# A change to a kernel

A Trainium2 kernel in raw Bass. Each change is traced through the code before it is run; then its result is given, and at the end why.

## The inputs

From the reference program:

~~~python
D_MODEL = 1024
BATCH = 1
SEQ = 1024
DEPTH = 1
DEC_BATCH = 8
DEC_SEQ = 8
PAST_LEN = 2048
PAGE_SIZE = 128
MIX_A = 512
A_GROUPS = 4
A_GW = MIX_A // A_GROUPS
CHUNK = 128
N_HEADS = 8
N_KV = 2
HEAD_DIM = 64
GQA = N_HEADS // N_KV
MIX_B = N_HEADS * HEAD_DIM
WINDOW = 128
IN_COLS = 2 * MIX_A + (N_HEADS + 2 * N_KV) * HEAD_DIM
REL_BUCKETS = 32
REL_MAX_EXACT = REL_BUCKETS // 2
REL_MAX_DIST = 128
N_MEM = 256
MEM_HEADS = 4
MEM_HEAD_DIM = 128
MEM_INNER = MEM_HEADS * MEM_HEAD_DIM
PEER_HEADS = 8
PEER_KEYS = 128
PEER_N = PEER_KEYS * PEER_KEYS
PEER_HALF = 128
PEER_QDIM = 2 * PEER_HALF
PEER_TOPK = 16
PEER_BLOCK = 128
EPS = 1e-6
kernel_name = 'hymba_gmlp_swa_peer_step'
~~~

The reference program's inputs, by name, type and shape:

~~~text
x_prompt: float32 [1, 1024, 1024]
x_sample: float32 [8, 8, 1024]
mem_prompt: float32 [1, 256, 1024]
cache_swa_k: float32 [1, 8, 128, 2, 64]
cache_swa_v: float32 [1, 8, 128, 2, 64]
cache_mem_k: float32 [1, 8, 256, 4, 128]
cache_mem_v: float32 [1, 8, 256, 4, 128]
norm_mix_g: float32 [1, 1024]
w_in: float32 [1, 1024, 1792]
ln_v_g: float32 [1, 512]
ln_v_b: float32 [1, 512]
spatial_w: float32 [1, 4, 128, 128]
spatial_b: float32 [1, 4, 128]
attn_sinks: float32 [1, 8]
rel_bias: float32 [32, 8]
norm_a_out_g: float32 [1, 512]
norm_b_out_g: float32 [1, 512]
w_out: float32 [1, 1024, 1024]
norm_mem_g: float32 [1, 1024]
norm_memsrc_g: float32 [1, 1024]
w_mq: float32 [1, 1024, 512]
w_mk: float32 [1, 1024, 512]
w_mv: float32 [1, 1024, 512]
w_mo: float32 [1, 512, 1024]
norm_ffn_g: float32 [1, 1024]
peer_wq: float32 [1, 1024, 2048]
peer_keys: float32 [1, 8, 2, 128, 128]
peer_u: float32 [1, 16384, 1024]
peer_v: float32 [1, 16384, 1024]
norm_final_g: float32 [1024]
~~~

## The kernel

This version passes the check below. Parts that the changes do not touch are left out, as marked.

~~~python
import numpy as np
import concourse.bass as bass
from concourse import mybir
from concourse.alu_op_type import AluOpType as ALU
F32 = mybir.dt.float32
F32R = mybir.dt.float32r
U32 = mybir.dt.uint32
ACT = mybir.ActivationFunctionType
AX = mybir.AxisListType
D = 1024
DC = D // 128
SEQ, DEC_B, DEC_L = 1024, 8, 8
SAMPLE = DEC_B * DEC_L
T = SEQ + SAMPLE
NT = SEQ // 128
GRP = 4
NH, NKV, HD = 8, 2, 64
MIXC = 512
KV = NKV * HD
IN_COLS = 2 * MIXC + NH * HD + 2 * KV
Q0, K0 = 2 * MIXC, 2 * MIXC + NH * HD
WIN = 128
SKEYS = WIN + DEC_L
NMEM, MH, MD = 256, 4, 128
MW = MH * MD
PH, PK, TOPK = 8, 128, 16
HK = PH * TOPK
NEG = -1e30
GONE = -3.0e38
EPS = 1e-6
BUCKETS = 32
TOEP = 384
TG = [(0, 364), (364, 364), (728, 360)]
NG = len(TG)
NQB = 2 * PH
NB = NQB + PK
SELECT0 = NQB + 2
PICK = 6
GATE0 = SELECT0 + PICK * (NT + 1)
QUADS = T // 4
GATE1 = GATE0 + QUADS // 4
HALF = 16
QUAD = 4
NQUAD = PK // QUAD
OGRP = 2 * (NT + 1)
O_BANKS = 6
C_ID, C_FLIP, C_TRIL, C_BD, C_IOTA, C_OH, C_MASK, C_ROW = 0, 128, 256, 384, 448, 576, 960, 1344
C_W = C_ROW + SAMPLE
def width(t):
    return SAMPLE if isinstance(t, int) and t == NT else 128
def hymba_step_kernel(nc, x, mem, kTc, vc, mkTc, mvc, swa_k_old, swa_v_old, gains, rows, final, w_in, w_out,
                      wsT, wsS, sbias, sbiasS, rel, sinks, w_mq, w_mk, w_mv, w_mo, wq, keysT, u_t, v_w,
                      consts, y, swa_kp, swa_vp, mem_k, mem_v, swa_ks, swa_vs, chunk_v):
    toep_d = nc.dram_tensor("toeplitz_rows", [NH, TOEP], F32).ap()
    x3_d = nc.dram_tensor("x_before_peer", [T, D], F32).ap()
    hid_d = nc.dram_tensor("hidden_after_gelu", [PK, 128, T], F32).ap()
    gates_d = nc.dram_tensor("gates", [PK, PK, T], F32).ap()
    base0 = nc.sbuf_base
    end = nc.sbuf_usable_end
    cursor = [base0]
    def sb(name, shape, dt=F32):
        size = int(np.prod(shape[1:])) * 4
        at = (cursor[0] + 31) // 32 * 32
        cursor[0] = at + size
        assert cursor[0] <= end, (name, cursor[0] - end)
        return nc.alloc_sbuf_tensor_at(name, shape, dt, offset=at)
    cst = sb("cst", [128, C_W])
# ... lines 68 to 90 left out
    PT = sb("PT", [128, NH, 2, 128])
# ... lines 92 to 108 left out
    cursor[0] = ab
# ... lines 110 to 119 left out
    cursor[0] = ab
# ... lines 121 to 127 left out
    cursor[0] = next_w
# ... lines 129 to 136 left out
    cursor[0] = ab
    xnc = sb("xnc", [128, 2, D])
    xf = sb("xf", [128, 2, DC, 128])
    cursor[0] = common
    gs = sb("gs", [128, 2, PK, 4 * HALF])
    oneA = sb("oneA", [128, 4, 4, 128])
    oneB = sb("oneB", [128, 4, 4, 128])
    after_g = cursor[0]
    cursor[0] = common
    skey = sb("skey", [128, NT + 2, 2 * PH, PK])
    assert cursor[0] <= after_g
    cursor[0] = after_g
# ... lines 149 to 154 left out
    hid = sb("hid", [128, 2, T])
    at_sel = cursor[0]
    kys = sb("kys", [128, 2 * PH, PK])
    cursor[0] = at_sel
    selT = sb("selT", [128, 3, T])
    v16 = sb("v16", [128, 2 * PH, TOPK])
    i16 = sb("i16", [128, 2 * PH, TOPK], U32)
    top = sb("top", [128, PH, TOPK])
    pos = sb("pos", [128, PH, TOPK], U32)
    prow = sb("prow", [128, 2, HK], U32)
    i16f = sb("i16f", [128, PH, TOPK])
    sel = sb("sel", [128, 2, 3, HK])
    gsum = sb("gsum", [128, 2, PH])
    cursor[0] = common
    vr = sb("vr", [128, 2, D])
    act_in = sb("act_in", [128, 2, T])
    gate_in = sb("gate_in", [128, 2, T])
# ... lines 172 to 176 left out
    cursor[0] = after_g
# ... lines 178 to 185 left out
    cursor[0] = common
    yo = sb("yo", [128, 2, D])
    ysq = sb("ysq", [128, D])
    ps = nc.alloc_psum_tensor("ps", [128, 8, 512], F32)
    def banks(a, n):
        return ps[:, a:a + n, :].rearrange("p a b -> p (a b)")
    sems = {}
    def sem(name):
        if name not in sems:
            sems[name] = nc.alloc_semaphore(name)
        return sems[name]
    def need(e, name, value):
        if not (isinstance(value, int) and value <= 0):
            e.wait_ge(sem(name), value)
    class Chain:
        def __init__(self, e, name):
            self.e, self.name, self.base, self.k, self.off = e, name, 0, 0, 0
        def __call__(self, ins):
            self.mark(ins)
            self.wait()
        def mark(self, ins):
            ins.then_inc(sem(self.name), 1)
            self.k += 1
        def wait(self):
            self.e.wait_ge(sem(self.name), self.off + (self.base + self.k))
        def enter(self, i, start, per):
            self.base += self.k - start * per
            self.k = 0
            self.off, self.per = i * per, per
        def leave(self, end):
            assert self.k == self.per, (self.name, self.k, self.per)
            self.base += end * self.per
            self.k, self.off = 0, 0
    class Drained:
        def __init__(self, e):
            self.e = e
        def __call__(self, ins):
            self.e.drain()
        def mark(self, ins):
            pass
        def wait(self):
            self.e.drain()
    SEEN = []
    def seen(e, name):
        e.sem_inc(sem(name), 1)
        if name not in SEEN:
            SEEN.append(name)
    def wide(ap, n):
        return ap.unsqueeze(len(ap.shape)).to_broadcast([*ap.shape, n])
    CONSTS_IN = 16 * 7
    def known(t, v):
        return isinstance(t, int) and t == v
    LAST = NT
    def pe_transposes(src, dst, p, done):
        for dc in range(DC):
            i = nc.tensor.transpose(dst[:, dc * 128:dc * 128 + p], src[0:p, dc * 128:(dc + 1) * 128],
                                    ident[0:p, 0:p])
        i.then_inc(sem(done), 1)
    def mm_sum(out, pairs, done=None):
        for k, (lhsT, rhs) in enumerate(pairs):
            i = nc.tensor.matmul(out, lhsT, rhs, start=(k == 0), stop=(k == len(pairs) - 1))
        if done:
            i.then_inc(sem(done), 1)
# ... lines 249 to 377 left out
    def at(ap, t):
        return ap[:, t, :] if isinstance(t, int) else ap[:, bass.ds(t, 1), :].squeeze(1)
    def x_square(e, m, src, p, col, name):
        e.drain()
        need(e, "a_rstd", m)
        nc.scalar.activation(sq[0:p, :], src, ACT.Square, accum_out=ssq[0:p, col:col + 1]).then_inc(sem(name), 1)
    def a_act(e, t, n):
        p = width(t)
        if t is not None:
# ... lines 387 to 389 left out
            if sample:
                e.wait_ge(sem("s_st"), 1)
                for kvh in range(NKV):
                    c = slice(kvh * 256, (kvh + 1) * 256)
                    nc.scalar.activation(STm[:, c], ps[:, 4 + 2 * kvh, 0:256], ACT.Copy).then_inc(sem("s_st_sb"), 1)
                    nc.scalar.activation(STn[:, c], ps[0:DEC_L, 5 + 2 * kvh, 0:256], ACT.Copy).then_inc(sem("s_st_sb"), 1)
            e.wait_ge(sem("a_stat"), t + 1)
            for h in range(NH):
# ... lines 398 to 402 left out
            if sample:
                nc.scalar.activation(PTm[:], ps[:, 4, :], ACT.Copy).then_inc(sem("a_ptA"), 1)
            elif first:
                nc.scalar.activation(PT[:, 4:8, 1, :], ps[:, 6:8, :].rearrange("p a (h k q) -> p (a h) k q", h=2, k=2)[:, :, 1, :], ACT.Copy).then_inc(sem("a_ptA"), 1)
            else:
                nc.scalar.activation(PT[:, 4:8, :, :].rearrange("p a b c -> p (a b c)"), banks(6, 2), ACT.Copy).then_inc(sem("a_ptA"), 1)
            if sample:
                e.wait_ge(sem("s_ot"), 1)
# ... lines 411 to 443 left out
    def rsqrt_mean(ch, src, dst, mean, p, c0, c1):
        ch(nc.gpsimd.tensor_scalar(var[0:p, c0:c1], src, mean, EPS, ALU.mult, ALU.add))
        return nc.gpsimd.tensor_tensor(dst, var[0:p, c0:c1], half[0:p, 0:c1 - c0], ALU.pow)
# ... lines 447 to 465 left out
    def gained(dst, src, which, p, lo, cnt):
        return nc.vector.tensor_tensor(dst[:, lo:lo + cnt, 0:p],
                                       src.rearrange("p (c t) -> p c t", t=128)[:, lo:lo + cnt, 0:p],
                                       wide(gain[:, which, lo:lo + cnt], p), ALU.mult)
# ... lines 470 to 565 left out
    def a_pe_tail(e):
        e.wait_ge(sem("a_y_ready"), NT + 1)
        pe_transposes(yA, banks(0, 2), SAMPLE, "a_yt")
        e.wait_ge(sem("a_yT"), (NT + 1) * 2)
        for k in range(2):
            c = slice(k * 512, k * 512 + 512)
            mm_sum(ps[0:SAMPLE, 2 + k, :], [(yT[:, dc, 0:SAMPLE], wout[:, dc, c]) for dc in range(DC)], "a_out")
    def a_dve_tail(e):
        e.wait_ge(sem("a_yt"), NT + 1)
        e.wait_ge(sem("a_out"), NT * 2)
        for k in range(2):
            gained(yT, banks(0, 2), 1, SAMPLE, k * 4, 4).then_inc(sem("a_yT"), 1)
        for k in range(2):
            c = slice(k * 512, k * 512 + 512)
            e.wait_ge(sem("a_out"), NT * 2 + k + 1)
            nc.vector.tensor_tensor(xres[0:SAMPLE, NT, c], xres[0:SAMPLE, NT, c], ps[0:SAMPLE, 2 + k, :],
                                    ALU.add).then_inc(sem("a_xmid"), 1)
    def setup_pe(e):
        e.wait_ge(sem("const_in"), CONSTS_IN)
        nc.tensor.matmul(ps[0:NH, 4, 0:TOEP], relS[:, :], cst[0:BUCKETS, C_OH:C_OH + TOEP], start=True,
                         stop=True).then_inc(sem("toep_mm"), 1)
        e.wait_ge(sem("toep_moved"), 16 * 2)
        for k in range(4):
            nc.tensor.matmul(ps[:, 4 + k, :], cst[:, C_FLIP:C_FLIP + 128],
                             hank[:, 2 * k:2 * k + 2, :].rearrange("p a b -> p (a b)"),
                             start=True, stop=True).then_inc(sem("bias_mm"), 1)
        e.wait_ge(sem("bias_ready"), 4)
    def setup_dve(e):
        e.wait_ge(sem("const_in"), CONSTS_IN)
        nc.vector.memset(half[:, :], -0.5).then_inc(sem("half_ready"), 1)
        e.wait_ge(sem("toep_mm"), 1)
        nc.vector.tensor_tensor(toepS, ps[0:NH, 4, 0:TOEP], cst[0:NH, C_MASK:C_MASK + TOEP], ALU.add).then_inc(sem("toep_sb"), 1)
        for k in range(4):
            e.wait_ge(sem("bias_mm"), k + 1)
            nc.vector.tensor_copy(bias[:, 2 * k:2 * k + 2, :].rearrange("p a b -> p (a b)"), ps[:, 4 + k, :]).then_inc(sem("bias_ready"), 1)
    def ws_dve(e):
        e.wait_ge(sem("tokens_ws_in"), 16 * 4)
        nc.vector.tensor_tensor(wsTs[:], wsTs[:], cst[:, C_TRIL:C_TRIL + 128].unsqueeze(1).to_broadcast([128, GRP, 128]),
                                ALU.mult).then_inc(sem("ws_ready"), 1)
        nc.vector.tensor_tensor(wsSs[:], wsSs[:], cst[0:SAMPLE, C_BD:C_BD + SAMPLE].unsqueeze(1).to_broadcast([SAMPLE, GRP, SAMPLE]),
                                ALU.mult).then_inc(sem("ws_ready"), 1)
    def s_bias_pe(e):
        e.wait_ge(sem("bias_ready"), 4)
        e.wait_ge(sem("a_o_ready"), NT)
        e.wait_ge(sem("a_kT"), NT + 1)
        for k in range(4):
            i = nc.tensor.matmul(ps[0:SAMPLE, 4 + k, 0:2 * SKEYS].rearrange("p (h s) -> p h s", h=2),
                                 cst[0:DEC_L, C_ROW:C_ROW + SAMPLE], bias[0:DEC_L, 2 * k:2 * k + 2, 0:SKEYS],
                                 start=True, stop=True)
        i.then_inc(sem("s_bias_mm"), 1)
        e.wait_ge(sem("s_bias"), 8)
    def s_bias_dve(e):
        e.wait_ge(sem("s_bias_mm"), 1)
        for k in range(4):
            nc.vector.tensor_copy(biasS[:, 2 * k:2 * k + 2, :],
                                  ps[0:SAMPLE, 4 + k, 0:2 * SKEYS].rearrange("p (h s) -> p h s", h=2)).then_inc(sem("s_bias"), 2)
    def m_pe(e, m):
        e.wait_ge(sem("m_xn"), m + 1)
        pe_transposes(xn, banks(0, 2), 128, "m_tx")
        e.wait_ge(sem("m_xT"), (m + 1) * 2)
        e.wait_ge(sem("m_w_in"), 16 * 2)
        for k, w in enumerate((wmk, wmv)):
            mm_sum(ps[:, 2 + k, :], [(xT[:, dc, :], w[:, dc, :]) for dc in range(DC)], "m_mm")
        e.wait_ge(sem("m_kv"), (m + 1) * 2)
        for h in range(MH):
            i = nc.tensor.transpose(ps[:, 4, h * 128:(h + 1) * 128], mkv[:, m, 0, h * 128:(h + 1) * 128], ident)
        i.then_inc(sem("m_ktr"), 1)
        e.wait_ge(sem("m_kT"), m + 1)
    def m_act(e, m):
        e.wait_ge(sem("mem_in"), (m + 1) * 16)
        need(e, "m_rstd", m)
        nc.scalar.activation(sq[:], memx, ACT.Square, accum_out=ssq[:, 0:1]).then_inc(sem("m_ssq"), 1)
        for k in range(2):
            e.wait_ge(sem("m_mm"), m * 2 + k + 1)
            nc.scalar.activation(mkv[:, m, k, :], ps[:, 2 + k, :], ACT.Copy).then_inc(sem("m_kv"), 1)
        e.wait_ge(sem("m_ktr"), m + 1)
        nc.scalar.activation(mkT[:, :, m * 128:(m + 1) * 128], ps[:, 4, :].rearrange("p (h t) -> p h t", h=MH),
                             ACT.Copy).then_inc(sem("m_kT"), 1)
    def m_pool(e, ch, m):
        e.wait_ge(sem("m_ssq"), m + 1)
        need(e, "m_xn", m)
        rsqrt_mean(ch, ssq[:, 0:1], rst[:, 0:1], 1.0 / D, 128, 0, 1).then_inc(sem("m_rstd"), 1)
    def m_dve(e, m):
        e.wait_ge(sem("m_rstd"), m + 1)
        need(e, "m_tx", m)
        nc.vector.tensor_scalar(xn[:], memx, rst[:, 0:1], None, ALU.mult).then_inc(sem("m_xn"), 1)
        e.wait_ge(sem("m_tx"), m + 1)
        need(e, "m_mm", m * 2)
        for k in range(2):
            gained(xT, banks(0, 2), 3, 128, k * 4, 4).then_inc(sem("m_xT"), 1)
# ... lines 656 to 716 left out
    def b_act(e, t, n):
        p = width(t)
        sample = isinstance(t, int) and t == LAST
        if t is not None:
            if sample:
                e.wait_ge(sem("s_bst"), 1)
                nc.scalar.activation(PTb[:, :, :, 0:SAMPLE], ps[:, 6, :].rearrange("p (h m t) -> p h m t", h=MH, m=2),
                                     ACT.Copy).then_inc(sem("s_bst_sb"), 1)
            e.wait_ge(sem("b_stat"), t + 1)
            need(e, "b_pt", t)
# ... lines 727 to 735 left out
        if t is not None:
            e.wait_ge(sem("b_pt"), t + 1)
            nc.scalar.activation(PTb[:, 2:4, :, 0:p].rearrange("p a b c -> p (a b) c"),
                                 ps[:, 7, :].rearrange("p (a c) -> p a c", c=128)[:, :, 0:p], ACT.Copy).then_inc(sem("b_ptA"), 1)
        m = 0 if n is None and t is None else (None if n is None else n + 1)
        if m is not None and not (isinstance(m, int) and m > LAST):
# ... lines 742 to 744 left out
    def b_pool(e, ch, t, n):
        m = 0 if n is None and t is None else (None if n is None else n + 1)
        if m is not None and not (isinstance(m, int) and m > LAST):
            mp = width(m)
            e.wait_ge(sem("b_xssq"), m + 1)
            need(e, "b_xn", m)
            seen(e, "b_xssq_seen")
            rsqrt_mean(ch, ssq[0:mp, 0:1], rst[0:mp, 0:1], 1.0 / D, mp, 0, 1).then_inc(sem("b_rstd"), 1)
    def b_dve(e, ch, t, n):
        p = width(t)
        if n is not None:
            np_ = width(n)
            e.wait_ge(sem("b_rstd"), n + 1)
            need(e, "b_tx", n)
            nc.vector.tensor_scalar(xn[0:np_, :], at(xres, n)[0:np_, :], rst[0:np_, 0:1], None, ALU.mult).then_inc(sem("b_xn"), 1)
        if t is not None:
            e.wait_ge(sem("b_s"), t + 1)
            ch(nc.vector.tensor_reduce(mxb[0:p, 0, :], banks(4, 2)[0:p, :].rearrange("p (h s) -> p h s", h=MH), AX.X, ALU.max))
            nc.vector.tensor_scalar(mxb[0:p, 1, :], mxb[0:p, 0, :], -1.0, None, ALU.mult).then_inc(sem("b_stat"), 1)
        if n is not None:
            e.wait_ge(sem("b_tx"), n + 1)
# ... lines 766 to 768 left out
        if t is not None:
            e.wait_ge(sem("b_exp"), (t + 1) * MH)
            ch(nc.vector.reciprocal(mxb[0:p, 3, :], mxb[0:p, 2, :]))
            nc.vector.tensor_tensor(Pm[0:p, :, :], Pm[0:p, :, :], wide(mxb[0:p, 3, :], NMEM), ALU.mult).then_inc(sem("b_p"), 1)
            e.wait_ge(sem("b_pt"), t + 1)
            nc.vector.tensor_copy(PTb[:, 0:2, :, 0:p].rearrange("p a b c -> p (a b) c"),
# ... lines 775 to 777 left out
            for k in range(2):
                c = slice(k * 512, k * 512 + 512)
                e.wait_ge(sem("b_out"), t * 2 + k + 1)
                nc.vector.tensor_tensor(at(xres, t)[0:p, c], at(xres, t)[0:p, c], ps[0:p, 4 + k, :], ALU.add).then_inc(sem("b_xmid"), 1)
    def cols(t):
        return slice(t * 128, t * 128 + width(t))
    def x_act(e):
        for n in range(NT + 1):
            p = width(n)
            need(e, "c_rstd", n)
            nc.scalar.activation(sq[0:p, :], xres[0:p, n, :], ACT.Square, accum_out=ssq[0:p, 0:1]).then_inc(sem("c_xssq"), 1)
            if n >= 1:
                x_high(e, n - 1)
        x_high(e, NT)
    def x_high(e, n):
        e.wait_ge(sem("c_xf"), n + 1)
        nc.scalar.activation(xh[:, :, cols(n)], xf[:, n % 2, :, 0:width(n)], ACT.Copy).then_inc(sem("xh_ready"), 1)
    def x_pool(e, ch):
        for n in range(NT + 1):
            p = width(n)
            e.wait_ge(sem("c_xssq"), n + 1)
            need(e, "c_xn", n)
            rsqrt_mean(ch, ssq[0:p, 0:1], rst[0:p, 0:1], 1.0 / D, p, 0, 1).then_inc(sem("c_rstd"), 1)
    def x_dve(e):
        def scaled(n):
            p = width(n)
            e.wait_ge(sem("c_rstd"), n + 1)
            need(e, "c_tx", n - 1)
            nc.vector.tensor_scalar(xnc[0:p, n % 2, :], xres[0:p, n, :], rst[0:p, 0:1], None, ALU.mult).then_inc(sem("c_xn"), 1)
        e.wait_ge(sem("mem_out"), 32)
        scaled(0)
        for n in range(NT + 1):
# ... lines 810 to 819 left out
            nc.vector.tensor_tensor(xl[:, :, cols(n)], xf[:, n % 2, :, 0:p], xh[:, :, cols(n)].bitcast(F32),
                                    ALU.subtract).then_inc(sem("xl_ready"), 1)
    def x_pe(e):
        for n in range(NT + 1):
            e.wait_ge(sem("c_xn"), n + 1)
            need(e, "c_xf", n - 1)
            pe_transposes(xnc[:, n % 2, :], banks(2 * (n % 2), 2), width(n), "c_tx")
    def hidden_block(e, g, par, after=None):
        e.wait_ge(sem("u_hi"), g + 1)
        e.wait_ge(sem("u_lo"), g + 1)
        for k, (o, w) in enumerate(TG):
            need(e, "gelu", (g - 2) * NG + k + 1)
            parts = [(a[:, par, dc * 128:(dc + 1) * 128], b[:, dc, o:o + w])
                     for dc in range(DC) for a, b in ((uh, xh), (uh, xl), (ul, xh))]
            mm_sum(ps[:, 3 * par + k, 0:w], parts, "hidden")
            if after:
                after(k)
    def key_scores(e, c):
        e.wait_ge(sem("gelu"), (c + 1) * NG)
        if c == 0:
            e.wait_ge(sem("keys_in"), 16)
        for ch in range(3):
            n = 3 * c + ch
            need(e, "keys_sb", n - 1)
            for t in range(4 * ch, min(4 * ch + 4, NT + 1)):
                i = nc.tensor.matmul(ps[0:width(t), 6 + n % 2, (t % 4) * 128:(t % 4 + 1) * 128], hid[:, c % 2, cols(t)],
                                     kys[:, c, :], start=True, stop=True)
            i.then_inc(sem("keys_mm"), 1)
    def picks_transposed(e, t, par):
        p = width(t)
        e.wait_ge(sem("c_sel"), t + 1)
        if known(t, 0):
            e.wait_ge(sem("keys_sb"), 3 * NQB)
        else:
            e.wait_ge(sem("c_selT"), t)
        for k in range(3):
            i = nc.tensor.transpose(ps[:, 6, k * 128:k * 128 + p], sel[0:p, par, k, :], ident[0:p, 0:p])
        i.then_inc(sem("c_selt"), 1)
    def gate_quad(e, n, q):
        e.wait_ge(sem("c_oneB"), n + 1)
        e.wait_ge(sem("c_gated"), n + 1)
        if isinstance(n, int) and n < 2:
            e.wait_ge(sem("c_selT"), NT + 1)
        else:
            e.wait_ge(sem("c_free"), n - 1)
        for k in range(4):
            i = nc.tensor.matmul(ps[:, 6 + q % 2, k * 128:(k + 1) * 128], oneA[:, q, k, :], oneB[:, q, k, :],
                                 start=True, stop=True)
        i.then_inc(sem("c_g"), 1)
    def gated_block(e, g, par, n):
        def after(k):
            gate_quad(e, n + k, k)
            if k == 2:
                gate_quad(e, n + 3, 3)
        hidden_block(e, g, par, after)
    def h_pe(e):
        e.wait_ge(sem("xl_ready"), NT + 1)
        for g in range(SELECT0):
            hidden_block(e, g, g % 2)
            if 0 < g <= NQB:
                key_scores(e, g - 1)
        def picking(t, par):
            for j in range(PICK):
                hidden_block(e, SELECT0 + t * PICK + j, j % 2)
            picks_transposed(e, t, par)
        picking(0, 0)
        with e.Fori(1, NT - 1, 2) as t:
            picking(t, 1)
            picking(t + 1, 0)
        picking(NT - 1, 1)
        picking(NT, 0)
        def gating(t, blocks):
            for j in range(blocks):
                gated_block(e, GATE0 + t * 8 + j, j % 2, t * 32 + j * 4)
        gating(0, 8)
        with e.Fori(1, NT) as t:
            gating(t, 8)
        gating(NT, 4)
        for g in range(GATE1, NB):
            hidden_block(e, g, g % 2)
    def split_high(e, g):
        e.wait_ge(sem(f"u_in_{g % 2}"), (g // 2 + 1) * 16)
        need(e, "hidden", (g - 1) * NG)
        nc.scalar.activation(uh[:, g % 2, :], ur[:, g % 2, :], ACT.Copy).then_inc(sem("u_hi"), 1)
    def gates_kept(e, n):
        hf = n // HALF
        e.wait_ge(sem("c_g"), n + 1)
        if n % HALF == 0 and hf >= 2:
            e.wait_ge(sem(f"gates_out_{hf % 2}"), hf // 2 * 16)
        s = n % HALF * 4
        nc.scalar.activation(gs[:, hf % 2, :, s:s + 4], ps[:, 6 + n % 2, :].rearrange("p (t j) -> p j t", t=4),
                             ACT.Copy).then_inc(sem("c_free"), 1)
    def h_act(e):
        split_high(e, 0)
        split_high(e, 1)
        for g in range(NB):
            quad = (g - GATE0) * 4 if GATE0 <= g < GATE1 else None
            for k, (o, w) in enumerate(TG):
                e.wait_ge(sem("hidden"), g * NG + k + 1)
                if k == 0 and g >= 2:
                    if g - 2 < NQB:
                        e.wait_ge(sem("keys_mm"), (g - 1) * 3)
                    else:
                        e.wait_ge(sem(f"hid_out_{g % 2}"), (g - NQB) // 2 * 16)
                nc.scalar.activation(hid[:, g % 2, o:o + w], ps[:, 3 * (g % 2) + k, 0:w],
                                     ACT.Copy if g < NQB else ACT.Gelu_apprx_tanh).then_inc(sem("gelu"), 1)
                if quad is not None:
                    gates_kept(e, quad + k)
            if g + 2 < NB:
                split_high(e, g + 2)
            if quad is not None:
                gates_kept(e, quad + 3)
            t, j = divmod(g - SELECT0, PICK)
            if 0 <= t <= NT and j == 3:
                p = width(t)
                e.wait_ge(sem("c_cen"), t + 1)
                nc.scalar.activation(sel[0:p, t % 2, 2, :], sel[0:p, t % 2, 2, :], ACT.Exp).then_inc(sem("c_exp"), 1)
            if 0 <= t <= NT and j == PICK - 1:
                p = width(t)
                e.wait_ge(sem("c_selt"), t + 1)
                nc.scalar.activation(selT[:, :, cols(t)], ps[:, 6, 0:384].rearrange("p (a b) -> p a b", a=3)[:, :, 0:p],
                                     ACT.Copy).then_inc(sem("c_selT"), 1)
    def split_low(e, g):
        e.wait_ge(sem("u_hi"), g + 1)
        nc.gpsimd.tensor_tensor(ul[:, g % 2, :], ur[:, g % 2, :], uh[:, g % 2, :].bitcast(F32), ALU.subtract).then_inc(sem("u_lo"), 1)
    def h_pool(e):
        def weighted(n):
            if n % 32 == 0:
                e.wait_ge(sem("c_selT"), n // 32 + 1)
            e.wait_ge(sem("c_oneA"), n + 1)
            nc.gpsimd.tensor_tensor(oneA[:, n % 4, :, :], oneA[:, n % 4, :, :], wide(selT[:, 2, 4 * n:4 * n + 4], 128),
                                    ALU.mult).then_inc(sem("c_gated"), 1)
        for g in range(GATE0 + 1):
            split_low(e, g)
        for g in range(GATE0, GATE1):
            n = (g - GATE0) * 4
            weighted(n)
            weighted(n + 1)
            split_low(e, g + 1)
            weighted(n + 2)
            weighted(n + 3)
        for g in range(GATE1 + 1, NB):
            split_low(e, g)
    def top16(ch, out16, idx16, vals, cnt):
        for k in range(cnt):
            nc.vector.max(out16[:, k, 0:8], vals[:, k, :])
        ch.wait()
        for k in range(cnt):
            nc.vector.max_index(idx16[:, k, 0:8], out16[:, k, 0:8], vals[:, k, :])
        ch.wait()
        for k in range(cnt):
            nc.vector.match_replace(out=vals[:, k, :], in_to_replace=out16[:, k, 0:8], in_values=vals[:, k, :], imm_value=GONE)
        ch.wait()
        for k in range(cnt):
            nc.vector.max(out16[:, k, 8:16], vals[:, k, :])
        ch.wait()
        for k in range(cnt):
            nc.vector.max_index(idx16[:, k, 8:16], out16[:, k, 8:16], vals[:, k, :])
        ch.wait()
    def picks(e, ch, t, between):
        p = width(t)
        own = skey[0:p, t + 1, :, :]
        flat = own.rearrange("p c n -> p (c n)")
        spare = skey[0:p, t, :, :].rearrange("p c n -> p (c n)")
        cand = flat.rearrange("p (h n) -> p h n", h=PH)
        top16(ch, v16[0:p], i16[0:p], own, 2 * PH)
        between()
        v16v = v16[0:p, :, :].rearrange("p (h s) k -> p h s k", s=2)
        i16v = i16[0:p, :, :].rearrange("p (h s) k -> p h s k", s=2)
        ch(nc.vector.tensor_tensor(flat.rearrange("p (h a b) -> p h a b", h=PH, a=TOPK), wide(v16v[:, :, 0, :], TOPK),
                                   v16v[:, :, 1, :].unsqueeze(2).to_broadcast([p, PH, TOPK, TOPK]), ALU.add))
        top16(ch, top[0:p], pos[0:p], cand, PH)
        need(e, "c_selt", t - 1)
        g2 = sel[0:p, t % 2, 2, :].rearrange("p (h k) -> p h k", h=PH)
        nc.vector.tensor_tensor(g2, top[0:p, :, :], top[0:p, :, 0:1].to_broadcast([p, PH, TOPK]), ALU.subtract).then_inc(sem("c_cen"), 1)
        posf = pos[0:p, :, :].rearrange("p a b -> p (a b)")
        nc.vector.tensor_scalar(prow[0:p, 0, :], posf, 4, None, ALU.logical_shift_right)
        nc.vector.tensor_copy(i16f[0:p, :, :], i16v[:, :, 1, :])
        ch(nc.vector.tensor_scalar(prow[0:p, 1, :], posf, 15, None, ALU.bitwise_and))
        iota16 = cst[0:p, C_IOTA:C_IOTA + TOPK].unsqueeze(1).to_broadcast([p, HK, TOPK])
        for s_, where, keys in ((0, flat, i16v[:, :, 0, :]), (1, spare, i16f[0:p, :, :])):
            slots = where.rearrange("p (c a) -> p c a", a=TOPK)
            heads = where.rearrange("p (h k a) -> p h k a", h=PH, k=TOPK)
            ch(nc.vector.tensor_tensor(slots, iota16, wide(prow[0:p, s_, :], TOPK), ALU.is_equal))
            ch(nc.vector.tensor_tensor(heads, heads, keys.unsqueeze(2).to_broadcast([p, PH, TOPK, TOPK]), ALU.mult))
            ch(nc.vector.tensor_reduce(sel[0:p, t % 2, s_, :], slots, AX.X, ALU.add))
    def softmaxed(e, ch, t):
        p = width(t)
        g2 = sel[0:p, t % 2, 2, :].rearrange("p (h k) -> p h k", h=PH)
        e.wait_ge(sem("c_exp"), t + 1)
        ch(nc.vector.tensor_reduce(gsum[0:p, 0, :], g2, AX.X, ALU.add))
        ch(nc.vector.reciprocal(gsum[0:p, 1, :], gsum[0:p, 0, :]))
        ch(nc.vector.tensor_tensor(g2, g2, wide(gsum[0:p, 1, :], TOPK), ALU.mult))
        e.sem_inc(sem("c_sel"), 1)
    def h_dve(e, ch):
        e.wait_ge(sem("x3_out"), (NT + 1) * 16)
        for n in range(3 * NQB):
            c, q = divmod(n, 3)
            e.wait_ge(sem("keys_mm"), n + 1)
            if q < 2:
                nc.vector.tensor_copy(skey[:, 1 + 4 * q:5 + 4 * q, c, :],
                                      ps[:, 6 + n % 2, :].rearrange("p (t k) -> p t k", t=4)).then_inc(sem("keys_sb"), 1)
            else:
                nc.vector.tensor_copy(skey[0:SAMPLE, NT + 1, c, :], ps[0:SAMPLE, 6 + n % 2, 0:128]).then_inc(sem("keys_sb"), 1)
        e.wait_ge(sem("keys_sb"), 3 * NQB)
        for t in range(NT + 1):
            picks(e, ch, t, (lambda: softmaxed(e, ch, t - 1)) if t else (lambda: None))
        softmaxed(e, ch, NT)
        iota = cst[:, C_IOTA:C_IOTA + 128].unsqueeze(1).to_broadcast([128, 4, 128])
        for n in range(QUADS):
            if n % 32 == 0:
                e.wait_ge(sem("c_selT"), n // 32 + 1)
            need(e, "c_g", n - 3)
            nc.vector.tensor_tensor(oneA[:, n % 4, :, :], iota, wide(selT[:, 0, 4 * n:4 * n + 4], 128),
                                    ALU.is_equal).then_inc(sem("c_oneA"), 1)
            nc.vector.tensor_tensor(oneB[:, n % 4, :, :], iota, wide(selT[:, 1, 4 * n:4 * n + 4], 128),
                                    ALU.is_equal).then_inc(sem("c_oneB"), 1)
    def output_quad(e, qd, par):
        e.wait_ge(sem("v_lo"), (qd + 1) * QUAD)
        e.wait_ge(sem("w_lo"), (qd + 1) * QUAD)
        for k in range(OGRP):
            t, h = divmod(k, 2)
            if known(qd, 0) and k < O_BANKS:
                if k == 0:
                    e.wait_ge(sem("gelu"), NB * NG)
            else:
                e.wait_ge(sem("added"), qd * OGRP + k - O_BANKS + 1)
            parts = [(a[par][:, b, cols(t)], v_[par][:, b, h * 512:(h + 1) * 512])
                     for b in range(QUAD) for a, v_ in ((wh, vh), (wl, vh), (wh, vl))]
            mm_sum(ps[0:width(t), k % O_BANKS, :], parts, "output")
    def o_pe(e):
        output_quad(e, 0, 0)
        output_quad(e, 1, 1)
        with e.Fori(2, NQUAD, 2) as qd:
            output_quad(e, qd, 0)
            output_quad(e, qd + 1, 1)
    def o_act(e):
        e.wait_ge(sem("c_g"), QUADS)
        for b in range(PK):
            qd, j = divmod(b, QUAD)
            par = qd % 2
            e.wait_ge(sem(f"v_in_{b % 2}"), (b // 2 + 1) * 16)
            if qd == 1 and j == 0:
                e.wait_ge(sem("hidden"), NB * NG)
            if qd >= 2:
                e.wait_ge(sem("output"), (qd - 1) * OGRP)
            nc.scalar.activation(vh[par][:, j, :], vr[:, b % 2, :], ACT.Copy).then_inc(sem("v_hi"), 1)
            e.wait_ge(sem("gated"), b + 1)
            nc.scalar.activation(wh[par][:, j, :], act_in[:, b % 2, :], ACT.Copy).then_inc(sem("w_hi"), 1)
        for t in range(NT + 1):
            p = width(t)
# ... lines 1071 to 1075 left out
    def o_pool(e, ch):
        for t in range(NT + 1):
            p = width(t)
            e.wait_ge(sem("y_ssq"), t + 1)
            need(e, "y_scaled", t)
            rsqrt_mean(ch, ssq[0:p, 0:1], rst[0:p, 0:1], 1.0 / D, p, 0, 1).then_inc(sem("y_rstd"), 1)
    def expert(e, b):
        qd, j = divmod(b, QUAD)
        par = qd % 2
        e.wait_ge(sem(f"act_in_{b % 2}"), (b // 2 + 1) * 16)
        e.wait_ge(sem(f"gate_in_{b % 2}"), (b // 2 + 1) * 16)
        nc.vector.tensor_tensor(act_in[:, b % 2, :], act_in[:, b % 2, :], gate_in[:, b % 2, :], ALU.mult).then_inc(sem("gated"), 1)
        e.wait_ge(sem("v_hi"), b + 1)
        nc.vector.tensor_tensor(vl[par][:, j, :], vr[:, b % 2, :], vh[par][:, j, :].bitcast(F32), ALU.subtract).then_inc(sem("v_lo"), 1)
        e.wait_ge(sem("w_hi"), b + 1)
        nc.vector.tensor_tensor(wl[par][:, j, :], act_in[:, b % 2, :], wh[par][:, j, :].bitcast(F32), ALU.subtract).then_inc(sem("w_lo"), 1)
    def summed(e, qd, k):
        t, h = divmod(k, 2)
        p = width(t)
        c = slice(h * 512, h * 512 + 512)
        e.wait_ge(sem("output"), qd * OGRP + k + 1)
        if qd == 0 and k == 0:
            e.wait_ge(sem("acc_in"), 32)
        nc.vector.tensor_tensor(acc[0:p, t, c], acc[0:p, t, c], ps[0:p, k % O_BANKS, :], ALU.add).then_inc(sem("added"), 1)
    def scaled_out(e, t):
        p = width(t)
        if t == 0:
            e.wait_ge(sem("final_gain_in"), 16)
        e.wait_ge(sem("y_rstd"), t + 1)
        if t >= 2:
            e.wait_ge(sem(f"y_out_{t % 2}"), t // 2 * 16)
        nc.vector.scalar_tensor_tensor(yo[0:p, t % 2, :], acc[0:p, t, :], rst[0:p, 0:1], fgain[0:p, :],
                                       op0=ALU.mult, op1=ALU.mult).then_inc(sem("y_scaled"), 1)
    def o_dve(e):
        e.wait_ge(sem("c_g"), QUADS)
        for b in range(QUAD):
            expert(e, b)
# ... lines 1113 to 1124 left out
    with nc.Block() as block:
# ... lines 1126 to 1227 left out
        def _(sp):
            def load(dst, src, name):
                sp.dma_start(dst, src).then_inc(sem(name), 16)
# ... lines 1231 to 1282 left out
            def block_in(g):
                if g >= 2:
                    sp.wait_ge(sem("u_lo"), g - 1)
                if g < NQB:
                    load(ur[:, g % 2, :].rearrange("p (c k) -> p c k", c=DC), wq[:, :, g * 128:(g + 1) * 128], f"u_in_{g % 2}")
                else:
                    load(ur[:, g % 2, :], u_t[:, g - NQB, :], f"u_in_{g % 2}")
            block_in(0)
            block_in(1)
            for g in range(NB):
                if g + 2 < NB:
                    block_in(g + 2)
                if g >= NQB:
                    sp.wait_ge(sem("gelu"), (g + 1) * NG)
                    load(hid_d[g - NQB], hid[:, g % 2, :], f"hid_out_{g % 2}")
                if g >= GATE0 + 3 and g < GATE1 and (g - GATE0) % 4 == 3:
                    hf = (g - GATE0) // 4
                    sp.wait_ge(sem("c_free"), (hf + 1) * HALF)
                    load(gates_d[:, :, hf * 4 * HALF:(hf + 1) * 4 * HALF], gs[:, hf % 2, :, :], f"gates_out_{hf % 2}")
            halves = QUADS // HALF
            sp.wait_ge(sem("gates_out_0"), (halves + 1) // 2 * 16)
            sp.wait_ge(sem("gates_out_1"), halves // 2 * 16)
            sp.wait_ge(sem("c_g"), QUADS)
            def expert_in(b):
                if b >= 2:
                    sp.wait_ge(sem("v_lo"), b - 1)
                load(vr[:, b % 2, :], v_w[:, b, :], f"v_in_{b % 2}")
                if b < 2:
                    sp.wait_ge(sem(f"hid_out_{b}"), 16)
                else:
                    sp.wait_ge(sem("w_lo"), b - 1)
                load(act_in[:, b % 2, :], hid_d[b], f"act_in_{b % 2}")
                if b >= 2:
                    sp.wait_ge(sem("gated"), b - 1)
                load(gate_in[:, b % 2, :], gates_d[:, b, :], f"gate_in_{b % 2}")
# ... lines 1318 to 1321 left out
            expert_in(3)
            sp.wait_ge(sem("hidden"), NB * NG)
            for k in range(2):
                sp.wait_ge(sem(f"hid_out_{k}"), PK // 2 * 16)
# ... lines 1326 to 1356 left out
def chunked(w):
    return np.ascontiguousarray(w.reshape(-1, 128, w.shape[-1]).transpose(1, 0, 2))
def by_chunk(v):
    return v.reshape(-1, 128).T
def laid_out(inp):
# ... lines 1362 to 1373 left out
    return dict(
# ... lines 1375 to 1382 left out
        wsT=wsT, wsS=np.tile(wsT[:DEC_L, :, :DEC_L], (DEC_B, 1, DEC_B)),
        sbias=l0["spatial_b"].T, sbiasS=np.tile(l0["spatial_b"].T[:DEC_L], (DEC_B, 1)),
# ... lines 1385 to 1389 left out
OUTS = dict(y=(T, D), swa_kp=(WIN, KV), swa_vp=(WIN, KV), mem_k=(NMEM, MW), mem_v=(NMEM, MW),
            swa_ks=(DEC_B, WIN, KV), swa_vs=(DEC_B, WIN, KV), chunk_v=(SAMPLE, MIXC))
def kernel(**inputs):
# ... lines 1393 to 1396 left out
    args = {k: nc.dram_tensor(k, v.shape, mybir.dt.from_np(v.dtype), kind="ExternalInput").ap() for k, v in arrays.items()}
    outs = {k: nc.dram_tensor("out_" + k, s, F32, kind="ExternalOutput").ap() for k, s in OUTS.items()}
# ... lines 1399 to 1407 left out
~~~

## The check

Each version is built for the chip and then run in the instruction-level simulator with its race detector on. The run must end, and the outputs must be finite and agree with the reference within bounds. A version can fail by a data race, a semaphore race, a deadlock, NaN or inf, wrong values, a read of memory that it has not written, or a refusal by the build. The simulator fills memory that was never written with NaN and refuses most reads of bytes that still belong to an earlier tile.

## Change 1, to the kernel above

~~~diff
--- before.py
+++ after.py
@@ -35,7 +35,7 @@
 NQB = 2 * PH
 NB = NQB + PK
 SELECT0 = NQB + 2
-PICK = 6
+PICK = 5
 GATE0 = SELECT0 + PICK * (NT + 1)
 QUADS = T // 4
 GATE1 = GATE0 + QUADS // 4
@@ -139,8 +139,8 @@
     xf = sb("xf", [128, 2, DC, 128])
     cursor[0] = common
     gs = sb("gs", [128, 2, PK, 4 * HALF])
-    oneA = sb("oneA", [128, 4, 4, 128])
-    oneB = sb("oneB", [128, 4, 4, 128])
+    oneA = sb("oneA", [128, 4, 4, 128], F32R)
+    oneB = sb("oneB", [128, 2, 4, 2, 128], F32R)
     after_g = cursor[0]
     cursor[0] = common
     skey = sb("skey", [128, NT + 2, 2 * PH, PK])
@@ -157,6 +157,7 @@
     kys = sb("kys", [128, 2 * PH, PK])
     cursor[0] = at_sel
     selT = sb("selT", [128, 3, T])
+    at_v16 = cursor[0]
     v16 = sb("v16", [128, 2 * PH, TOPK])
     i16 = sb("i16", [128, 2 * PH, TOPK], U32)
     top = sb("top", [128, PH, TOPK])
@@ -165,6 +166,10 @@
     i16f = sb("i16f", [128, PH, TOPK])
     sel = sb("sel", [128, 2, 3, HK])
     gsum = sb("gsum", [128, 2, PH])
+    after_small = cursor[0]
+    cursor[0] = at_v16
+    gh = sb("gh", [128, T], F32R)
+    assert cursor[0] <= after_small
     cursor[0] = common
     vr = sb("vr", [128, 2, D])
     act_in = sb("act_in", [128, 2, T])
@@ -824,96 +829,107 @@
             e.wait_ge(sem("c_xn"), n + 1)
             need(e, "c_xf", n - 1)
             pe_transposes(xnc[:, n % 2, :], banks(2 * (n % 2), 2), width(n), "c_tx")
-    def hidden_block(e, g, par, after=None):
+    def h_bank(g, k):
+        return (g * NG + k) % 4
+    def hidden_block(e, g, like, quads=None):
+        par = like % 2
         e.wait_ge(sem("u_hi"), g + 1)
         e.wait_ge(sem("u_lo"), g + 1)
         for k, (o, w) in enumerate(TG):
-            need(e, "gelu", (g - 2) * NG + k + 1)
+            need(e, "gelu", g * NG + k - 3)
             parts = [(a[:, par, dc * 128:(dc + 1) * 128], b[:, dc, o:o + w])
                      for dc in range(DC) for a, b in ((uh, xh), (uh, xl), (ul, xh))]
-            mm_sum(ps[:, 3 * par + k, 0:w], parts, "hidden")
-            if after:
-                after(k)
+            for m, (lhsT, rhs) in enumerate(parts):
+                i = nc.tensor.matmul(ps[:, h_bank(like, k), 0:w], lhsT, rhs, start=(m == 0), stop=(m == len(parts) - 1))
+                if m == len(parts) - 1:
+                    i.then_inc(sem("hidden"), 1)
+                if quads is not None and (k * len(parts) + m) % 18 == 17:
+                    q = (k * len(parts) + m) // 18
+                    gate_quad(e, quads + q, q)
     def key_scores(e, c):
         e.wait_ge(sem("gelu"), (c + 1) * NG)
         if c == 0:
             e.wait_ge(sem("keys_in"), 16)
         for ch in range(3):
             n = 3 * c + ch
-            need(e, "keys_sb", n - 1)
+            need(e, "keys_sb", n - 3)
             for t in range(4 * ch, min(4 * ch + 4, NT + 1)):
-                i = nc.tensor.matmul(ps[0:width(t), 6 + n % 2, (t % 4) * 128:(t % 4 + 1) * 128], hid[:, c % 2, cols(t)],
+                i = nc.tensor.matmul(ps[0:width(t), 4 + n % 4, (t % 4) * 128:(t % 4 + 1) * 128], hid[:, c % 2, cols(t)],
                                      kys[:, c, :], start=True, stop=True)
             i.then_inc(sem("keys_mm"), 1)
     def picks_transposed(e, t, par):
         p = width(t)
         e.wait_ge(sem("c_sel"), t + 1)
-        if known(t, 0):
-            e.wait_ge(sem("keys_sb"), 3 * NQB)
-        else:
-            e.wait_ge(sem("c_selT"), t)
+        e.wait_ge(sem("keys_sb"), 3 * NQB)
+        e.wait_ge(sem("c_selT_turn"), t + 1)
         for k in range(3):
             i = nc.tensor.transpose(ps[:, 6, k * 128:k * 128 + p], sel[0:p, par, k, :], ident[0:p, 0:p])
         i.then_inc(sem("c_selt"), 1)
     def gate_quad(e, n, q):
         e.wait_ge(sem("c_oneB"), n + 1)
-        e.wait_ge(sem("c_gated"), n + 1)
         if isinstance(n, int) and n < 2:
             e.wait_ge(sem("c_selT"), NT + 1)
         else:
             e.wait_ge(sem("c_free"), n - 1)
         for k in range(4):
-            i = nc.tensor.matmul(ps[:, 6 + q % 2, k * 128:(k + 1) * 128], oneA[:, q, k, :], oneB[:, q, k, :],
-                                 start=True, stop=True)
+            i = nc.tensor.matmul(ps[:, 4 + 2 * (q % 2) + k // 2, (k % 2) * 256:(k % 2) * 256 + 256], oneA[:, q, k, :],
+                                 oneB[:, q % 2, k, :, :].rearrange("p a b -> p (a b)"), start=True, stop=True)
         i.then_inc(sem("c_g"), 1)
-    def gated_block(e, g, par, n):
-        def after(k):
-            gate_quad(e, n + k, k)
-            if k == 2:
-                gate_quad(e, n + 3, 3)
-        hidden_block(e, g, par, after)
     def h_pe(e):
         e.wait_ge(sem("xl_ready"), NT + 1)
         for g in range(SELECT0):
-            hidden_block(e, g, g % 2)
+            hidden_block(e, g, g)
             if 0 < g <= NQB:
                 key_scores(e, g - 1)
-        def picking(t, par):
+        def picking(t, like):
             for j in range(PICK):
-                hidden_block(e, SELECT0 + t * PICK + j, j % 2)
-            picks_transposed(e, t, par)
+                hidden_block(e, SELECT0 + t * PICK + j, SELECT0 + like * PICK + j)
+            if like >= 1:
+                picks_transposed(e, t - 1, (like - 1) % 2)
         picking(0, 0)
-        with e.Fori(1, NT - 1, 2) as t:
-            picking(t, 1)
-            picking(t + 1, 0)
-        picking(NT - 1, 1)
-        picking(NT, 0)
+        with e.Fori(1, NT, 4) as t:
+            for k in range(4):
+                picking(t + k, 1 + k)
+        picks_transposed(e, NT, NT % 2)
         def gating(t, blocks):
             for j in range(blocks):
-                gated_block(e, GATE0 + t * 8 + j, j % 2, t * 32 + j * 4)
+                hidden_block(e, GATE0 + t * 8 + j, GATE0 + j, t * 32 + j * 4)
         gating(0, 8)
         with e.Fori(1, NT) as t:
             gating(t, 8)
         gating(NT, 4)
         for g in range(GATE1, NB):
-            hidden_block(e, g, g % 2)
+            hidden_block(e, g, g)
     def split_high(e, g):
         e.wait_ge(sem(f"u_in_{g % 2}"), (g // 2 + 1) * 16)
         need(e, "hidden", (g - 1) * NG)
         nc.scalar.activation(uh[:, g % 2, :], ur[:, g % 2, :], ACT.Copy).then_inc(sem("u_hi"), 1)
-    def gates_kept(e, n):
+    def quad_gates(n, part):
+        return ps[:, 4 + 2 * (n % 2):6 + 2 * (n % 2), :].rearrange("p b (t s j) -> p s j (b t)", t=2, s=2)[:, part, :, :]
+    def kept(n):
+        s = n % HALF * 4
+        return gs[:, n // HALF % 2, :, s:s + 4]
+    def gates_high(e, n):
         hf = n // HALF
         e.wait_ge(sem("c_g"), n + 1)
         if n % HALF == 0 and hf >= 2:
             e.wait_ge(sem(f"gates_out_{hf % 2}"), hf // 2 * 16)
-        s = n % HALF * 4
-        nc.scalar.activation(gs[:, hf % 2, :, s:s + 4], ps[:, 6 + n % 2, :].rearrange("p (t j) -> p j t", t=4),
-                             ACT.Copy).then_inc(sem("c_free"), 1)
+        nc.scalar.activation(kept(n), quad_gates(n, 0), ACT.Copy).then_inc(sem("c_ghi"), 1)
+    def picks_kept(e, t):
+        p = width(t)
+        e.wait_ge(sem("c_selt"), t + 1)
+        nc.scalar.activation(selT[:, :, cols(t)], ps[:, 6, 0:384].rearrange("p (a b) -> p a b", a=3)[:, :, 0:p],
+                             ACT.Copy).then_inc(sem("c_selT"), 1)
+        e.wait_ge(sem("c_selT"), t + 1)
+        e.sem_inc(sem("c_selT_turn"), 1)
+    def gates_out(e, hf):
+        e.wait_ge(sem("c_free"), (hf + 1) * HALF)
+        e.dma_start(gates_d[:, :, hf * 4 * HALF:(hf + 1) * 4 * HALF], gs[:, hf % 2, :, :]).then_inc(sem(f"gates_out_{hf % 2}"), 16)
     def h_act(e):
+        e.sem_inc(sem("c_selT_turn"), 1)
         split_high(e, 0)
         split_high(e, 1)
         for g in range(NB):
-            quad = (g - GATE0) * 4 if GATE0 <= g < GATE1 else None
             for k, (o, w) in enumerate(TG):
                 e.wait_ge(sem("hidden"), g * NG + k + 1)
                 if k == 0 and g >= 2:
@@ -921,44 +937,31 @@
                         e.wait_ge(sem("keys_mm"), (g - 1) * 3)
                     else:
                         e.wait_ge(sem(f"hid_out_{g % 2}"), (g - NQB) // 2 * 16)
-                nc.scalar.activation(hid[:, g % 2, o:o + w], ps[:, 3 * (g % 2) + k, 0:w],
+                if GATE0 <= g < GATE1:
+                    gates_high(e, (g - GATE0) * 4 + k)
+                nc.scalar.activation(hid[:, g % 2, o:o + w], ps[:, h_bank(g, k), 0:w],
                                      ACT.Copy if g < NQB else ACT.Gelu_apprx_tanh).then_inc(sem("gelu"), 1)
-                if quad is not None:
-                    gates_kept(e, quad + k)
+                if k == 0 and GATE0 + 4 <= g <= GATE1 and (g - GATE0) % 4 == 0:
+                    gates_out(e, (g - GATE0) // 4 - 1)
             if g + 2 < NB:
                 split_high(e, g + 2)
-            if quad is not None:
-                gates_kept(e, quad + 3)
+            if GATE0 <= g < GATE1:
+                gates_high(e, (g - GATE0) * 4 + 3)
             t, j = divmod(g - SELECT0, PICK)
             if 0 <= t <= NT and j == 3:
                 p = width(t)
                 e.wait_ge(sem("c_cen"), t + 1)
                 nc.scalar.activation(sel[0:p, t % 2, 2, :], sel[0:p, t % 2, 2, :], ACT.Exp).then_inc(sem("c_exp"), 1)
-            if 0 <= t <= NT and j == PICK - 1:
-                p = width(t)
-                e.wait_ge(sem("c_selt"), t + 1)
-                nc.scalar.activation(selT[:, :, cols(t)], ps[:, 6, 0:384].rearrange("p (a b) -> p a b", a=3)[:, :, 0:p],
-                                     ACT.Copy).then_inc(sem("c_selT"), 1)
+            if 1 <= t <= NT and j == PICK - 1:
+                picks_kept(e, t - 1)
+            if t == NT and j == PICK - 1:
+                picks_kept(e, NT)
+                nc.scalar.activation(gh[:], selT[:, 2, :], ACT.Copy).then_inc(sem("gh_ready"), 1)
     def split_low(e, g):
         e.wait_ge(sem("u_hi"), g + 1)
         nc.gpsimd.tensor_tensor(ul[:, g % 2, :], ur[:, g % 2, :], uh[:, g % 2, :].bitcast(F32), ALU.subtract).then_inc(sem("u_lo"), 1)
     def h_pool(e):
-        def weighted(n):
-            if n % 32 == 0:
-                e.wait_ge(sem("c_selT"), n // 32 + 1)
-            e.wait_ge(sem("c_oneA"), n + 1)
-            nc.gpsimd.tensor_tensor(oneA[:, n % 4, :, :], oneA[:, n % 4, :, :], wide(selT[:, 2, 4 * n:4 * n + 4], 128),
-                                    ALU.mult).then_inc(sem("c_gated"), 1)
-        for g in range(GATE0 + 1):
-            split_low(e, g)
-        for g in range(GATE0, GATE1):
-            n = (g - GATE0) * 4
-            weighted(n)
-            weighted(n + 1)
-            split_low(e, g + 1)
-            weighted(n + 2)
-            weighted(n + 3)
-        for g in range(GATE1 + 1, NB):
+        for g in range(NB):
             split_low(e, g)
     def top16(ch, out16, idx16, vals, cnt):
         for k in range(cnt):
@@ -1018,22 +1021,38 @@
             e.wait_ge(sem("keys_mm"), n + 1)
             if q < 2:
                 nc.vector.tensor_copy(skey[:, 1 + 4 * q:5 + 4 * q, c, :],
-                                      ps[:, 6 + n % 2, :].rearrange("p (t k) -> p t k", t=4)).then_inc(sem("keys_sb"), 1)
+                                      ps[:, 4 + n % 4, :].rearrange("p (t k) -> p t k", t=4)).then_inc(sem("keys_sb"), 1)
             else:
-                nc.vector.tensor_copy(skey[0:SAMPLE, NT + 1, c, :], ps[0:SAMPLE, 6 + n % 2, 0:128]).then_inc(sem("keys_sb"), 1)
+                nc.vector.tensor_copy(skey[0:SAMPLE, NT + 1, c, :], ps[0:SAMPLE, 4 + n % 4, 0:128]).then_inc(sem("keys_sb"), 1)
         e.wait_ge(sem("keys_sb"), 3 * NQB)
         for t in range(NT + 1):
             picks(e, ch, t, (lambda: softmaxed(e, ch, t - 1)) if t else (lambda: None))
         softmaxed(e, ch, NT)
-        iota = cst[:, C_IOTA:C_IOTA + 128].unsqueeze(1).to_broadcast([128, 4, 128])
+        e.wait_ge(sem("c_selT"), NT + 1)
+        e.wait_ge(sem("gh_ready"), 1)
+        ch(nc.vector.tensor_tensor(selT[:, 2, :], selT[:, 2, :], gh[:].bitcast(F32), ALU.subtract))
+        iota = cst[:, C_IOTA:C_IOTA + 128]
+        def operands(n):
+            need(e, "c_g", n - 3)
+            nc.vector.tensor_tensor(oneA[:, n % 4, :, :], iota.unsqueeze(1).to_broadcast([128, 4, 128]),
+                                    wide(selT[:, 0, 4 * n:4 * n + 4], 128), ALU.is_equal).then_inc(sem("c_oneA"), 1)
+            need(e, "c_g", n - 1)
+            for k in range(4):
+                tok = slice(4 * n + k, 4 * n + k + 1)
+                nc.vector.tensor_scalar(oneB[:, n % 2, k, 0, :], iota, selT[:, 1, tok], gh[:, tok].bitcast(F32),
+                                        ALU.is_equal, ALU.mult)
+                i = nc.vector.tensor_scalar(oneB[:, n % 2, k, 1, :], iota, selT[:, 1, tok], selT[:, 2, tok],
+                                            ALU.is_equal, ALU.mult)
+            i.then_inc(sem("c_oneB"), 1)
+        def gates_low(n):
+            e.wait_ge(sem("c_ghi"), n + 1)
+            nc.vector.tensor_tensor(kept(n), kept(n), quad_gates(n, 1), ALU.add).then_inc(sem("c_free"), 1)
+        operands(0)
+        operands(1)
         for n in range(QUADS):
-            if n % 32 == 0:
-                e.wait_ge(sem("c_selT"), n // 32 + 1)
-            need(e, "c_g", n - 3)
-            nc.vector.tensor_tensor(oneA[:, n % 4, :, :], iota, wide(selT[:, 0, 4 * n:4 * n + 4], 128),
-                                    ALU.is_equal).then_inc(sem("c_oneA"), 1)
-            nc.vector.tensor_tensor(oneB[:, n % 4, :, :], iota, wide(selT[:, 1, 4 * n:4 * n + 4], 128),
-                                    ALU.is_equal).then_inc(sem("c_oneB"), 1)
+            gates_low(n)
+            if n + 2 < QUADS:
+                operands(n + 2)
     def output_quad(e, qd, par):
         e.wait_ge(sem("v_lo"), (qd + 1) * QUAD)
         e.wait_ge(sem("w_lo"), (qd + 1) * QUAD)
@@ -1295,10 +1314,6 @@
                 if g >= NQB:
                     sp.wait_ge(sem("gelu"), (g + 1) * NG)
                     load(hid_d[g - NQB], hid[:, g % 2, :], f"hid_out_{g % 2}")
-                if g >= GATE0 + 3 and g < GATE1 and (g - GATE0) % 4 == 3:
-                    hf = (g - GATE0) // 4
-                    sp.wait_ge(sem("c_free"), (hf + 1) * HALF)
-                    load(gates_d[:, :, hf * 4 * HALF:(hf + 1) * 4 * HALF], gs[:, hf % 2, :, :], f"gates_out_{hf % 2}")
             halves = QUADS // HALF
             sp.wait_ge(sem("gates_out_0"), (halves + 1) // 2 * 16)
             sp.wait_ge(sem("gates_out_1"), halves // 2 * 16)
~~~

### Trace

1. Hunks in order.
- PICK 6→5.
- oneA becomes F32R. oneB becomes [128,2,4,2,128] F32R.
- gh [128,T] F32R is laid over v16 and the buffers after it.
- Hidden banks become (3g+k)%4. Gate quads go between matmuls.
- Key scores use banks 4–7.
- picks_transposed runs one tile later, gated by c_selT_turn.
- Each gate quad fills two banks. ACT copies the high part (c_ghi) and DVE adds the low part (c_free).
- The gates_out DMA moves from SP to ACT.
- Pool loses `weighted`, and c_gated goes with it.
- DVE gets operands and gates_low.

2. Counts. NT=8, T=1088, QUADS=272, NQB=16, SELECT0=18. GATE0=18+45=63, GATE1=63+68=131, NB=144, so the gate phase fits. The loop `e.Fori(1, NT, 4)` gives t=1 and 5, which cover tiles 1..8. The old loop `Fori(1, NT - 1, 2)` followed by explicit NT-1 shows that the end is exclusive. gating(NT,4) ends at g=130, n=271.

3. Do `like` banks agree with ACT's true g? In picking, t=5 stands for like=1: 20 blocks apart, 60%4=0 and parity is even. In gating, 8 blocks are 24 steps, 24%4=0. ACT reads `h_bank(g, k)`, the same bank. Reuse needs gelu ≥ 3g+k-3, which covers item 3g+k-4, the previous user of that bank. At g=0 the values are negative or zero, so there is no wait; banks 0–3 were then last read by x_dve, and `xl_ready` ≥ 9 stands first. Agreed.

4. Key scores: bank 4+n%4, with keys_sb ≥ n-3, so DVE has copied n-4 out. ACT's hid reuse still waits for keys_mm (g-1)*3, which PE meets with key_scores(g-2) after block g-1. Closed.

5. Can picking lock up? PE does picks_transposed(t-1) after the five blocks of tile t. It waits for c_sel ≥ t, set by softmaxed(t-1) inside picks(t), which needs c_exp ≥ t, given by ACT at (t-1, j=3). The turn is 1 at start and t+1 after picks_kept(0..t-1); picks_transposed(t) asks t+1. ACT waits in picks_kept(t-1) at (t, 4), after the gelu of that block, and PE owes it nothing but the transposes. DVE picks(t) needs c_selt ≥ t-1, the transposes of t-2, issued after tile t-1. At the end, picks_transposed(8) needs turn 9 = 1+8, and ACT performs picks_kept(7) before picks_kept(8). No cycle. The sel slot (like-1)%2 has the parity of t-1, because (t-1)%4=0 at loop entry.

6. Who else uses gh's bytes? gh takes 4352 bytes; v16, i16, top, pos, prow and i16f total 1024+1024+512+512+1024+512=4608, so sel and gsum are not touched. The last DVE reads are in picks(8), before c_sel 9; PE waits for that, then ACT waits for c_selt 9 and only then writes gh. ACT's own read of selT follows `e.wait_ge(sem("c_selT"), t + 1)`. DVE subtracts in selT[:,2] only after gh_ready. The ordering holds.

7. The space of oneA and oneB: 8192 bytes each, as before. gs 65536+16384=81920, equal to skey, so the assert stands. DVE writes oneA after its own last use of skey, and ACT writes gs only after c_g, later still.

8. Gate matmul operands. Both are F32R, written as F32R by DVE. oneA holds ones and zeros. oneB holds (iota==col)*gh and (iota==col)*rest. The two pointer scalars of each tensor_scalar are both F32 [128,1], the shared dtype the Vector engine requires. The split keeps the gate accurate after rounding. Output is 256 columns at 0 or 256 of one bank: inside 2 KiB. Two start=True groups in one bank do not accumulate further, so the cleared bits of the first do no harm. The mid-block quads write banks 4–7 while the open hidden group is in 0–3: zero regions are per bank, as the Trainium skill's PSUM page states.

9. Layout: matmul k lands in bank k//2, half k%2, as (s j). The view `"p b (t s j) -> p s j (b t)"` has b step 512 and t step 256, which merge into four tokens with step 256, token 2b+t=k. Part 0 is the high part. kept(n) is [128,128,4]. Matches.

10. Does c_oneB alone cover oneA and the seven unmarked oneB writes? All sit earlier on the Vector queue, which the skill calls strict FIFO; the increment is on the last of them. That orders them for PE. c_oneA is left without a waiter, harmless.

11. Slot reuse. operands(n) waits c_g ≥ n-3 for oneA slot n%4 (last reader quad n-4) and c_g ≥ n-1 for oneB slot n%2 (last reader n-2). Right for n=2 (c_g ≥ 1) and n=271 (≥ 270).

12. PSUM of quads: PE quad n waits c_free ≥ n-1, so gates_low(n-2) is done, and before it gates_high(n-2) through c_ghi. Quads 0 and 1 wait c_selT 9, so bank 6 is read out. ACT and DVE on one bank pair are ordered by c_ghi; quad n+1 is in the other pair. No collision.

13. Cycle in gating? 72 matmuls put quads after indices 17, 35, 53 and 71. Quad 1 of block g needs gates_low of quad 3 of g-1; ACT reaches that gates_high after hidden k=2 of g-1 and split_high(g+1), which needs hidden g*3, already complete. Quad 2 needs quad 0 of the same block: ACT gets there with hidden k=0, complete before k=2 starts. Quad 3 needs quad 1, after hidden k=1. operands(n+2) needs c_g n+1, already implied by c_ghi. All progress.

14. gates_out at g=67,71,…,131 gives hf=0..16. It waits c_free 16(hf+1); those gates_high calls lie in block g-1 or earlier. gates_high(32) at g=71, k=0 waits gates_out_0 ≥ 16, issued at g=67. SP's final waits, 9*16 and 8*16, match 17 DMAs.

15. ACT writes kept(n+1) while DVE adds into kept(n): neighbouring four-column strips, disjoint bytes.

16. After the phase: SP loads vr over gs only after both gates_out waits. Output banks 4,5 might meet gates_low(270), but output_quad waits v_lo, incremented by DVE after its gate loop. o_act and o_dve are partly left out; the printed parts order this.

17. Pool now splits all g. ul[g%2] reuse is guarded by u_hi, itself after hidden (g-1)*3.

18. No fault found. The riskiest new access is DVE's add on gs and PSUM after ACT's copy, closed by `e.wait_ge(sem("c_ghi"), n + 1)` and PE's c_free wait. The remaining doubt is the unmarked oneB writes and the F32R forms. The forecast is a pass.

Verdict before the run: it passes the check (chance of passing: 84 in 100).

### Result

The version passed the check.

## Why change 1 passed

A near version failed with a data race:

~~~text
PsumBankConflict: PSUM bank conflict (core 0): PE WRITE(ps) and the earlier Activation READ(ps) both use PSUM bank 2, partitions 0-31, and nothing orders them: the earlier instruction is Activation instruction #541 and engine PE is only synchronized with Activation instructions through #537.
Prior Instruction I-1703 : ACT Activation wait:S[hid_out_0]>=368 out=[dt.float32@hid_118_set:[[2176, 128], [1, 364]]] in=[dt.float32@ps_set+1024:[[4096, 128], [1, 364]], 0, 1, 0] func=ActivationFunctionType.Gelu_apprx_tanh  update:S[gelu]++1
[cut]
~~~

From that version to this one:

~~~diff
--- before.py
+++ after.py
@@ -891,5 +891,4 @@
             for k in range(4):
                 picking(t + k, 1 + k)
-        picking(NT, NT)
         picks_transposed(e, NT, NT % 2)
         def gating(t, blocks):
~~~

The place that could most easily have broken is how often PE issues each hidden block. `with e.Fori(1, NT, 4) as t:` has an exclusive end and steps by 4, so t is 1 and 5, and `picking(t + k, 1 + k)` covers tiles 1 to 8. Only `picks_transposed(e, NT, NT % 2)` remains. Blocks 18 to 62 are then issued once each, and `need(e, "gelu", g * NG + k - 3)` protects a bank's previous user, item 3g+k-4.

The near version adds `picking(NT, NT)`, which issues blocks 58 to 62 again. ACT's gelu count has already passed the waits that start this repeat, so they protect nothing.

In the message, `hid_out_0` >= 368 on an even block gives g=62, k=0; item 186 uses bank 2, as reported. PE was synchronized through #537. That fits the wait of g=62, k=2 for gelu 185. The likely writer is the repeat's first block, g=58, k=0: item 174, bank 2, waiting only for gelu 171. The printed part of the message does not name the PE instruction's block.

In the passing version, bank 2 is next written by item 190 (g=63, k=1), which waits for gelu 187 and so for that read. The rule comes from the code and the message: a wait whose count is computed from the item number protects a buffer only if each item is issued once. That PSUM bank accesses must be ordered is also in the Trainium skill's PSUM page.

The trace in hindsight. The forecast was right. Step 2 decided it: the trips t=1 and 5, with four `picking` calls each, "cover tiles 1..8", so no block is repeated, and step 3 showed that the gelu wait covers item 3g+k-4. Step 3's claim about who last read banks 0–3 leans on `x_dve`, and step 16 on `o_act` and `o_dve`, all partly left out. The pass settles, for the simulator, the doubts of step 18 about the unmarked oneB writes and the F32R forms; the chip was not run.

To carry over. When a loop is re-rolled around counted semaphores, list which trips the loop and the calls left beside it issue: a repeated trip meets its waits with stale counts and overwrites a bank still being read.
